# A change to a kernel

A Trainium2 kernel in Tile. Each change is traced through the code before it is run; then its result is given, and at the end why.

## The inputs

From the reference program:

~~~python
D_MODEL = 1024
BATCH = 1
SEQ = 512
DEPTH = 2
N_MIXERS = 2
N_POOL_LAYERS = (DEPTH + 1) // 2
N_ATTN_LAYERS = DEPTH // 2
ALPHA = (2.0 * DEPTH) ** 0.25
BETA = (8.0 * DEPTH) ** -0.25
LN_EPS = 1e-5
POOL_WINDOWS = (2, 4, 8, 16)
N_GROUPS = len(POOL_WINDOWS)
GROUP_W = D_MODEL // N_GROUPS
HEAD_DIM = 64
N_HEADS = D_MODEL // (2 * HEAD_DIM)
V_DIM = 2 * HEAD_DIM
D_ATTN = N_HEADS * V_DIM
Q_BLOCK = 128
NUM_BUCKETS = 32
MAX_EXACT = NUM_BUCKETS // 2
MAX_DISTANCE = 128
D_FF = ((int(math.ceil(8 * D_MODEL / 3)) + 255) // 256) * 256
kernel_name = "hybrid_pool_diffattn_deepnorm"
_drawn_inputs = setup_inputs
def setup_inputs(seed: int = 0) -> dict:
    key = jax.random.key(seed)
    ks = jax.random.split(key, 20)
    f32 = jnp.float32
    nrm = lambda k, s: jax.random.normal(k, s, f32)
    x = nrm(ks[0], (BATCH, SEQ, D_MODEL))
    pool_w = nrm(ks[1], (N_POOL_LAYERS, N_GROUPS, GROUP_W, GROUP_W)) * (GROUP_W ** -0.5) * BETA
    pool_scale = 1.0 + 0.02 * nrm(ks[2], (N_POOL_LAYERS, D_MODEL))
    w_qk = nrm(ks[3], (N_ATTN_LAYERS, D_MODEL, 2 * D_ATTN)) * (D_MODEL ** -0.5)
    w_v = nrm(ks[4], (N_ATTN_LAYERS, D_MODEL, D_ATTN)) * (D_MODEL ** -0.5) * BETA
    w_qkv = jnp.concatenate([w_qk, w_v], axis=-1)
    w_o = nrm(ks[5], (N_ATTN_LAYERS, D_ATTN, D_MODEL)) * (D_ATTN ** -0.5) * BETA
    lam_p = 0.1 * nrm(ks[6], (N_ATTN_LAYERS, 4, HEAD_DIM))
    subln_g = 1.0 + 0.02 * nrm(ks[7], (N_ATTN_LAYERS, V_DIM))
    rel_table = 0.5 * nrm(ks[8], (NUM_BUCKETS, N_HEADS))
    w_gate = nrm(ks[9], (DEPTH, D_MODEL, D_FF)) * (D_MODEL ** -0.5) * BETA
    w_up = nrm(ks[10], (DEPTH, D_MODEL, D_FF)) * (D_MODEL ** -0.5) * BETA
    w_down = nrm(ks[11], (DEPTH, D_FF, D_MODEL)) * (D_FF ** -0.5) * BETA
    ln_mix_g = 1.0 + 0.02 * nrm(ks[12], (DEPTH, D_MODEL))
    ln_mix_b = 0.02 * nrm(ks[13], (DEPTH, D_MODEL))
    ln_ffn_g = 1.0 + 0.02 * nrm(ks[14], (DEPTH, D_MODEL))
    ln_ffn_b = 0.02 * nrm(ks[15], (DEPTH, D_MODEL))
    return {"x": x, "pool_w": pool_w, "pool_scale": pool_scale, "w_qkv": w_qkv, "w_o": w_o,
            "lam_p": lam_p, "subln_g": subln_g, "rel_table": rel_table, "w_gate": w_gate,
            "w_up": w_up, "w_down": w_down, "ln_mix_g": ln_mix_g, "ln_mix_b": ln_mix_b,
            "ln_ffn_g": ln_ffn_g, "ln_ffn_b": ln_ffn_b}
def setup_inputs(seed=0):
    import zlib
    import numpy as np
    out = dict(_drawn_inputs(seed))
    spreads = {}
    factors = {'pool_scale': 8.0, 'subln_g': 8.0}
    for name, (base, spread) in spreads.items():
        noise = np.random.default_rng([zlib.crc32(name.encode()), seed]).standard_normal(out[name].shape)
        drawn = base * np.exp(spread * noise) if base else spread * noise
        out[name] = __import__('jax').numpy.asarray(drawn.astype(out[name].dtype))
    for name, factor in factors.items():
        out[name] = (out[name] * factor).astype(out[name].dtype)
    return out
~~~

## The kernel

This version passes the check below. Parts that the changes do not touch are left out, as marked.

~~~python
import math
from contextlib import ExitStack
import ml_dtypes
import numpy as np
import concourse.bass as bass
import concourse.tile as tile
from concourse import mybir
from concourse._compat import with_exitstack
from concourse.masks import make_identity
F32 = mybir.dt.float32
F32R = mybir.dt.float32r
BF16 = mybir.dt.bfloat16
AF = mybir.ActivationFunctionType
ALU = mybir.AluOpType
P = 128
S = 512
D = 1024
FF = 2816
DEPTH = 2
KB = D // P
SB = S // P
FB = FF // P
HEADS = 8
HD = 64
WINDOWS = (2, 4, 8, 16)
GW = D // 4
# ... lines 27 to 33 left out
LINE = 640
NEAR = 512
BAND = 144
OFF = [0, 128, 384, 768]
AOFF = [896, 256, 640, 0]
AW = 1408
NSC = 1280
WBUFS = 6
# ... lines 42 to 48 stand in the diff
def trunk(ctx, tc, x, wall, pscale, lam_p, subln, table, lng, lnb, band, first, onehot, out):
    nc = tc.nc
    keep = ctx.enter_context(tc.tile_pool(name="keep", bufs=1))
    ps = ctx.enter_context(tc.tile_pool(name="ps", bufs=8, space=bass.MemoryType.PSUM))
    dram = ctx.enter_context(tc.tile_pool(name="dram", bufs=1, space=bass.MemoryType.DRAM))
    def bank(name):
        return ps.tile([P, 512], F32, tag="bank", name=name)
    xt = keep.tile([P, 2, 2, KB, 256], F32R, name="xt")
    def region(name):
        return keep.tile([P, 8192], F32R, tag="region", name=name)
    pooled = region("pooled").rearrange("p (i k t) -> p i k t", i=2, k=KB)
    ph, pl = pooled[:, 0], pooled[:, 1]
    def weight_pair(name):
        return tuple(
            keep.tile([P, 1024], F32R, tag=f"w{q}", name=f"{name}{q}", bufs=WBUFS) for q in "hl"
        )
    first_pair = weight_pair("pw0")
    res = keep.tile([P, SB, D], F32, name="res")
    def load_x(s):
        for d in range(2):
            c = slice(d * 512, (d + 1) * 512)
            nc.sync.dma_start(out=res[:, s, c], in_=x[s * P : (s + 1) * P, c])
    parts = {}
# ... lines 72 to 83 stand in the diff
            nc.scalar.mul(dst_h, src, scale)
            nc.vector.scalar_tensor_tensor(
                dst_l, src, scale, dst_h.bitcast(F32), op0=ALU.mult, op1=ALU.subtract
            )
        else:
            nc.scalar.copy(dst_h, src)
            (low or nc.vector).tensor_tensor(dst_l, src, dst_h.bitcast(F32), op=ALU.subtract)
    def ready(upto, low=None):
        while divided[0] < min(upto, total):
# ... lines 93 to 95 left out
            split(h, l, raws.pop(c), low=low)
# ... lines 97 to 103 left out
        nc.tensor.matmul(acc, ah, bh, start=start, stop=False)
        nc.tensor.matmul(acc, ah, bl, start=False, stop=False)
        nc.tensor.matmul(acc, al, bh, start=False, stop=stop)
    ident = keep.tile([P, P], F32, name="ident")
    make_identity(nc, ident)
    mhalf = keep.tile([P, 1], F32, name="mhalf")
    nc.gpsimd.memset(mhalf, -0.5)
    eps_t = keep.tile([P, 1], F32, name="eps_t")
    nc.gpsimd.memset(eps_t, EPS)
    gT = keep.tile([P, 2 * DEPTH, KB], F32, name="gT")
    bT = keep.tile([P, 2 * DEPTH, KB], F32, name="bT")
    def x_at(k, lo, hi):
        if hi - lo > 256:
            return tuple(xt[:, :, i, k, :] for i in range(2))
        a = lo // 256
        return tuple(xt[:, a, i, k, lo - 256 * a : hi - 256 * a] for i in range(2))
    def wide(acc, lo, hi):
        return acc.rearrange("p (a b) -> p a b", a=2) if hi - lo > 256 else acc[:, lo:hi]
    gbs = {}
    def load_gb(n):
        gb = keep.tile([P, 2, D], F32, tag="gb", name=f"gb{n}")
        nc.sync.dma_start(out=gb[:, 0, :], in_=lng[n : n + 1, :].broadcast_to([P, D]))
        nc.sync.dma_start(out=gb[:, 1, :], in_=lnb[n : n + 1, :].broadcast_to([P, D]))
        gbs[n] = gb
    def residual(s, d, acc, scale=ALPHA):
        z = res[:, s, d * 512 : (d + 1) * 512]
        nc.vector.scalar_tensor_tensor(z, z, scale, acc, op0=ALU.mult, op1=ALU.add)
    stats = {}
    def stat(n, s, d):
        if (n, s) not in stats:
            stats[n, s] = keep.tile([P, 2, 6], F32, tag="st", name=f"st{n}_{s}", bufs=4)
        nc.vector.bn_stats(stats[n, s][:, d, :], res[:, s, d * 512 : (d + 1) * 512])
    scales = {}
    def spread_of(n, s):
        mv = keep.tile([P, 2], F32, tag="mv", name=f"mv{n}_{s}", bufs=2)
        nc.vector.bn_aggr(mv, stats.pop((n, s)))
        rs = keep.tile([P, 1], F32, tag="rs", name=f"rs{n}_{s}", bufs=2)
        nc.vector.tensor_scalar(rs, mv[:, 1:2], scalar1=EPS, scalar2=None, op0=ALU.add)
        nc.gpsimd.tensor_tensor(rs, rs, mhalf, op=ALU.pow)
        scales[n, s] = (mv, rs)
    def norm(n, s, done=None):
        if (n, s) not in scales:
            spread_of(n, s)
        mv, rs = scales.pop((n, s))
        z = res[:, s, :]
        if not done:
            nc.vector.tensor_scalar(
                z, z, scalar1=mv[:, 0:1], scalar2=rs, op0=ALU.subtract, op1=ALU.mult
            )
            return
        gb = gbs[n]
        halves = [slice(d * 512, (d + 1) * 512) for d in range(2)]
        for c in halves:
            nc.vector.scalar_tensor_tensor(
                z[:, c], z[:, c], mv[:, 0:1], gb[:, 0, c], op0=ALU.subtract, op1=ALU.mult
            )
        for c in halves:
            nc.vector.scalar_tensor_tensor(
                z[:, c], z[:, c], rs, gb[:, 1, c], op0=ALU.mult, op1=ALU.add
            )
            done(s, c)
    def affine(n, s):
        z = res[:, s, :]
        gb = gbs[n]
        nc.vector.tensor_tensor(z, z, gb[:, 0, :], op=ALU.mult)
        nc.vector.tensor_tensor(z, z, gb[:, 1, :], op=ALU.add)
    turns = {}
    def transposed(n, s):
        turns[n, s] = [bank(f"pt{n}_{s}_{i}") for i in range(2)]
        for kk in range(KB):
            nc.tensor.transpose(
                turns[n, s][kk // 4][:, kk % 4 * P : (kk % 4 + 1) * P],
# ... lines 176 to 184 stand in the diff
                    y[:, k, :],
                    pt[:, k * P : (k + 1) * P],
                    AF.Identity,
                    bias=bT[:, n, kk : kk + 1],
                    scale=gT[:, n, kk : kk + 1],
# ... lines 190 to 198 stand in the diff
        bnd = pp.tile([P, 4, BAND], BF16, name="bnd")
        nc.scalar.dma_start(out=bnd, in_=band)
        load_x(0)
        d0 = pp.tile([16, 4, 16], F32, name="d0")
        nc.scalar.dma_start(out=d0, in_=first)
        scrow = pp.tile([1, D], F32, name="scrow")
        nc.scalar.dma_start(out=scrow, in_=pscale)
        load_x(1)
# ... lines 207 to 211 left out
        tb = pp.tile([33, HEADS], F32, name="tb")
# ... lines 213 to 216 left out
        for t, src in ((gT, lng), (bT, lnb)):
            nc.sync.dma_start(out=t, in_=src.rearrange("n (k p) -> p n k", p=P))
# ... lines 219 to 225 left out
        xnh, xnl = (
            xt[:, i].rearrange("p a k s -> p (a k s)").rearrange("p (s d) -> p s d", s=SB)
            for i in range(2)
        )
        def split_x(s, d, low=None):
            c = slice(d * 512, (d + 1) * 512)
            split(xnh[:, s, c], xnl[:, s, c], res[:, s, c], low=low)
# ... lines 233 to 236 left out
        warm = bank("warm")
# ... lines 238 to 242 left out
        split(fh[:16, :, 0:16], fl[:16, :, 0:16], d0)
        split_x(0, 1)
        split(sch, scl, scrow)
        split_x(1, 0)
        nc.scalar.copy(bh[:, :, P : P + BAND], bnd)
        split_x(1, 1)
        pw = []
        def scale_weights(c):
            raw = raws[c]
            for j in range(2):
                r = raw[:, j * 512 : (j + 1) * 512].rearrange("p (k e) -> p k e", k=2)
                nc.vector.tensor_tensor(
# ... lines 255 to 257 left out
                    op=ALU.mult,
                )
        def pool_weights(c):
            h, l = weight_pair(f"pw{c}") if c else first_pair
            split(h, l, raws.pop(c))
# ... lines 263 to 274 left out
        def low(t, ks):
            for k in ks:
                g = k // 2
                o = made[0, g][:, (k % 2) * 256 : (k % 2 + 1) * 256]
                if t == 0:
                    mm(o, xk(xnh, 0, k), fh[:, g, :], start=k % 2 == 0, stop=False)
                    mm(o, xk(xnh, 0, k), fl[:, g, :], start=False, stop=False)
                    mm(o, xk(xnl, 0, k), fh[:, g, :], start=False, stop=False)
                else:
                    mm(o, xk(xnh, 1, k), bh[:, g, 0:256], start=False, stop=False)
                    mm(o, xk(xnl, 1, k), bh[:, g, 0:256], start=False, stop=k % 2 == 1)
# ... lines 286 to 303 left out
        def mixed(s, *ds):
# ... lines 305 to 307 left out
            for g in [2 * d + i for d in ds for i in range(2)]:
                h, l = pw[g // 2]
                o = acc[g // 2][:, (g % 2) * GW : (g % 2 + 1) * GW]
                for k in range(2):
                    kk = 2 * g + k
                    c0 = (g % 2) * 512 + k * GW
# ... lines 314 to 329 left out
        for g in range(4):
            made[1, g] = bank(f"pool1_{g}")
# ... lines 332 to 353 left out
        tbh = pp.tile([33, HEADS], F32R, name="tbh")
        tbl = pp.tile([33, HEADS], F32R, name="tbl")
        ohr = pp.tile([33, NEAR], F32R, name="ohr")
        split(tbh, tbl, tb)
        nc.scalar.copy(ohr, oh_)
# ... lines 359 to 361 left out
        lines_bank = bank("lines")
        mm(lines_bank[:HEADS], tbh, ohr, start=True, stop=False)
        mm(lines_bank[:HEADS], tbl, ohr, start=False, stop=True)
# ... lines 365 to 370 left out
        turned(0, 0)
        summed(2, 1)
        spread_of(0, 2)
        turned(0, 1)
# ... lines 375 to 381 left out
        line = pp.tile([HEADS, LINE], F32, name="line")
        far = pp.tile([HEADS, 1], F32, name="far")
        nc.gpsimd.memset(line[:, NEAR:], 0.0)
        nc.scalar.copy(far, lines_bank[:HEADS, NEAR - 1 :])
        nc.scalar.activation(
            line[:, :NEAR], lines_bank[:HEADS], AF.Identity, bias=far, scale=-1.0
        )
        nc.scalar.dma_start(out=lines, in_=line)
        load_gb(0)
    base = [2]
    ROWS = [slice(k, k + n) for k, n in PAIRS]
# ... lines 393 to 411 stand in the diff
            held = [fetched[0] - divided[0]]
            def fetch_item(j):
                p, i = items[j]
                w = 512 * PAIRS[i][1]
                t = keep.tile([P, 1024], F32, tag="raw", name=f"r{layer}_{j}", bufs=RAWS)[:, :w]
                src = {"P1": 0, "P2": 2, "Q3": 3}
                if p in src:
                    nc.sync.dma_start(out=t, in_=block(i, src[p]))
                else:
                    m = {"Q5": 0, "P6": 3, "P7": 1, "Q4": 2}[p]
                    nc.sync.dma_start(out=t, in_=tsum[m, i, :, :w])
                drops[j] = t
            def refill():
                while held[0] < RAWS:
                    if fetched[0] < c1:
                        fetch(fetched[0] + 1)
                    elif fetched_items[0] < len(items):
                        fetch_item(fetched_items[0])
                        fetched_items[0] += 1
# ... lines 431 to 459 stand in the diff
                for d in pair if kind == "sum" else (c,):
                    uses[d] = (kind, j)
            halves = {j: parts[c0 + j] for j in range(divided[0] - c0)}
            finished = set(halves)
# ... lines 464 to 473 stand in the diff
                    if kind == "sum":
                        tt(t, raws[pair[0]], raws[pair[1]], op=ALU.add)
                    elif kind == "cast":
                        halves[j] = weight_pair(f"g{layer}_{j}")
# ... lines 478 to 484 stand in the diff
                            raws.pop(d)
                            held[0] -= 1
            def ahead(upto):
                advance(upto)
                if upto > len(chunks):
                    prepare(upto - len(chunks), upto - len(chunks))
            def product(acc, j, lo, hi):
                h, l = halves[j]
                for k in range(KB):
                    mm3(
                        wide(acc, lo, hi),
                        (h[:, k * P : (k + 1) * P], l[:, k * P : (k + 1) * P]),
                        x_at(k, lo, hi),
                        k == 0,
                        k == KB - 1,
                    )
            def gated(f, pg, pu):
                sg = keep.tile([P, S], F32, tag="y", name=f"sg{layer}_{f}", bufs=2)
                nc.scalar.activation(sg, pg, AF.Silu)
                tt(hid[:, f, :], sg, pu, op=ALU.mult)
            def quarter(a, i, b):
# ... lines 506 to 539 stand in the diff
                yield
            terms = {}
# ... lines 542 to 595 stand in the diff
                for g in list(behind):
                    if next(g, g) is g:
                        behind.remove(g)
            def split_item(j):
                w = 512 * PAIRS[items[j][1]][1]
                h, l = (t[:, :w] for t in weight_pair(f"d{layer}_{j}"))
                split(h, l, drops.pop(j))
                made[j] = (h, l)
            def left(j):
# ... lines 605 to 607 left out
                t = xs[:, j // 2 % 4, :, o : o + m, :]
                if p in ("P7", "Q3"):
                    nc.gpsimd.dma_start(out=t.bitcast(F32), in_=ssum[:, 0 if p == "P7" else 1, :, r, :])
                else:
                    q = slice(r.start + HALF, r.stop + HALF)
                    src = {
                        "P1": hid[:, r, :256], "Q5": hid[:, r, 256:], "P6": hid[:, r, :256],
                        "P2": hid[:, q, :256], "Q4": hid[:, q, 256:],
                    }[p]
                    if p == "P6":
                        tt(src, hid[:, r, 256:], src, op=ALU.subtract)
                    split(t[:, 0], t[:, 1], src)
                made[j] += (t[:, 0], t[:, 1])
            def prepare(upto, lefts):
                while prepared[0] < min(upto, len(items)):
                    refill()
                    split_item(prepared[0])
                    held[0] -= 1
                    prepared[0] += 1
# ... lines 627 to 710 stand in the diff
                    elif p == "Q3":
                        tt(first, acc, first, op=ALU.subtract)
# ... lines 713 to 740 stand in the diff
            fetched[0] = divided[0] = c1 + FB
            def store(s, c):
                nc.sync.dma_start(out=out[s * P : (s + 1) * P, c], in_=res[:, s, c])
            def add_to(s, d, acc, scale=1.0, op=ALU.add):
                z = res[:, s, d * 512 : (d + 1) * 512]
                nc.vector.scalar_tensor_tensor(z, z, scale, acc, op0=ALU.mult, op1=op)
            def multiply(j, accs, which):
                p, i = items[j]
                wh, wl, h, l = made[j]
                first = p in ("P1", "Q5", "P2") and i == 0
                last = i == len(PAIRS) - 1
                m = PAIRS[i][1]
                for s in which:
                    for k in range(m):
                        r = slice(s * P, (s + 1) * P)
                        c = slice(k * 512, (k + 1) * 512)
                        for e, (x, y) in enumerate(((h, wh), (h, wl), (l, wh))):
                            nc.tensor.matmul(
                                accs[s], x[:, k, r], y[:, c],
                                start=first and k == 0 and e == 0,
                                stop=last and k == m - 1 and e == 2,
                                skip_group_check=True,
                            )
            tail = len(PAIRS) if final else 3
            banks = {}
            done = store if final else None
            for p in DOWN:
                j0 = DOWN.index(p) * len(PAIRS)
                if p in ("P1", "Q5", "P2"):
                    banks[p] = [bank(f"{p}_{layer}_{s}") for s in range(2)]
                accs = banks[{"P1": "P1", "Q5": "Q5", "Q3": "Q5", "P2": "P2"}.get(p, "P1")]
                together = len(PAIRS) - (tail if p == "Q4" else 0)
                for i in range(together):
                    j = j0 + i
                    prepare(j + 5, j + 4)
                    if p == "Q4":
                        if i == together - 1:
                            prepare(len(items), len(items))
                            ready(c1 + FB + 2)
# ... lines 780 to 784 left out
                    multiply(j, accs, range(2))
                for s in range(2):
                    if p == "P1":
                        add_to(s, 0, accs[s], ALPHA)
                    elif p == "Q5":
                        add_to(2 + s, 1, accs[s], ALPHA)
                    elif p == "P6":
                        add_to(s, 1, accs[s], ALPHA, op=ALU.subtract)
                    elif p == "Q3":
                        add_to(s, 1, accs[s])
                        stat(n, s, 1)
                    elif p == "P7":
                        add_to(2 + s, 1, accs[s], op=ALU.subtract)
                        stat(n, 2 + s, 1)
                    elif p == "P2":
                        add_to(s, 0, accs[s])
                        stat(n, s, 0)
                    elif p == "Q4":
# ... lines 803 to 823 left out
    def attention(late):
        n = 2
        with tc.tile_pool(name="attn", bufs=1) as ap:
# ... lines 827 to 857 left out
            whole = region("heads").rearrange("p (h i t) -> p h i t", h=HEADS, i=2)
# ... lines 859 to 928 left out
            def score_block(h, q):
                (qh, ql), (kh, kl) = qk[h, "q"], qk[h, "k"]
                mn, sm, _ = mid[h]
                w = (q + 1) * P
                wide = max(w, 256)
                accs = [bank(f"s{h}_{q}_{c}") for c in range(2)]
# ... lines 935 to 952 left out
            def combine(h, q):
                _, sm, w1 = mid[h]
# ... lines 955 to 1029 left out
            for h in range(HEADS):
# ... lines 1031 to 1039 left out
                if 0 < h <= SB:
                    affine(n - 1, h - 1)
                if h == SB + 1:
# ... lines 1043 to 1045 left out
                if h + 1 < HEADS:
                    load_bias(h + 1)
                accs = [bank(f"{nm}{h}") for nm in "qk"]
                w = take(2)
                if h == 0:
                    query(accs[0], w[0], 0, 256)
                    late()
                    query(accs[1], w[1], 0, 256)
                ready(where[0] + 1)
                query(accs[0], w[0], 256 if h == 0 else 0, 512)
                split_query(h, "q", accs[0])
                if h > 0:
                    transposed(h - 1)
                query(accs[1], w[1], 256 if h == 0 else 0, 512)
                if h == 0:
                    split_query(h, "k", accs[1])
                    start_values(1, 0)
                ready(where[0] + 2)
                if h > 0:
                    split_query(h, "k", accs[1])
# ... lines 1066 to 1071 left out
                if h == HEADS - 1:
# ... lines 1073 to 1079 left out
            combine(HEADS - 1, 3)
            ws = take(4)
            last = HEADS - 1
# ... lines 1083 to 1086 left out
            for s in range(SB):
# ... lines 1088 to 1091 left out
                for d in range(2):
                    residual(s, d, acc[d])
            ws = take(4)
            for s in range(SB):
                acc = gather(1, s, ws)
                if s == 0:
                    ready(where[0] + 1)
                for d in range(2):
# ... lines 1100 to 1115 stand in the diff
    large = MAX_EXACT + (
        np.log(nf / np.float32(MAX_EXACT)) / np.float32(math.log(MAX_DISTANCE / MAX_EXACT))
        * np.float32(NUM_BUCKETS - MAX_EXACT)
    ).astype(np.int32)
    return np.where(nn < MAX_EXACT, nn, np.minimum(large, NUM_BUCKETS - 1))
def constants():
    i = np.arange(P)[:, None]
    t = np.arange(256)[None, :]
    band = np.zeros((P, 4, BAND), np.float32)
    first = np.zeros((16, 4, 16), np.float32)
    for g, w in enumerate(WINDOWS):
# ... lines 1127 to 1130 left out
        first[:, g] = np.where((r >= 0) & (r < w), np.float32(1.0) / cnt, 0) - (r == 0)
# ... lines 1132 to 1135 left out
    return band.astype(ml_dtypes.bfloat16), first, onehot
def layout(w):
    def cols(m, width):
        k, n = m.shape
# ... lines 1140 to 1142 left out
    pieces.append(pw.reshape(2, 2, 2, P, GW).transpose(0, 3, 1, 2, 4).reshape(2, P, 1024))
    def ffn(layer):
        g = cols(w["w_gate"][layer], P)
        u = cols(w["w_up"][layer], P)
        for k in range(HALF):
            f = [k, k + HALF]
            if k in SPLIT:
                halves = [m[f][:, :, h : h + 4] for m, h in ((g, 0), (u, 0), (u, 4), (g, 4))]
                pieces.append(np.stack(halves).transpose(0, 2, 1, 3, 4).reshape(4, P, 1024))
            else:
                pieces.append(np.stack([g[f], u[f]], 1).reshape(4, P, 1024))
        d = w["w_down"][layer].reshape(2, HALF, P, 2, 512)
        for k, n in PAIRS:
            q = d[:, k : k + n].transpose(0, 3, 2, 1, 4)
            if n == 2:
                pieces.append(q.reshape(4, P, 1024))
            else:
                pieces.append(q.reshape(2, 2, P, 512).transpose(0, 2, 1, 3).reshape(2, P, 1024))
    ffn(0)
    qkv = w["w_qkv"][0]
    q = cols(qkv[:, :D], P).reshape(HEADS, P, 1024)
    k = cols(qkv[:, D : 2 * D], P).reshape(HEADS, P, 1024)
    v = cols(qkv[:, 2 * D :], 256)
    v = v.reshape(4, P, 2, 1024).transpose(0, 2, 1, 3)
    for h in range(HEADS):
        if h % 2 == 0:
            pieces.append(v[h // 2])
        pieces.append(np.stack([q[h], k[h]]))
    pieces.append(w["w_o"][0].reshape(HEADS, P, D))
    ffn(1)
    return np.ascontiguousarray(np.concatenate(pieces, 0))
def kernel(**inputs):
# ... lines 1175 to 1177 left out
    band, first, onehot = constants()
# ... lines 1179 to 1198 left out
    args = [
        nc.dram_tensor(n, a.shape, mybir.dt.from_np(a.dtype), kind="ExternalInput").ap()
        for n, a in arrays.items()
    ]
    args.append(nc.dram_tensor("out", (S, D), F32, kind="ExternalOutput").ap())
# ... lines 1204 to 1207 left out
~~~

## The check

Each version is built for the chip and then run in the instruction-level simulator with its race detector on. The run must end, and the outputs must be finite and agree with the reference within bounds. A version can fail by a data race, a semaphore race, a deadlock, NaN or inf, wrong values, a read of memory that it has not written, or a refusal by the build. The simulator fills memory that was never written with NaN and refuses most reads of bytes that still belong to an earlier tile. Tile gives a tile its slot at its first write; tiles of one tag take their slots in the order in which the code first writes them, while other ready work may be reordered; a deadlock over slots is found when the kernel is built. The race detector takes semaphore waits and drains, with what follows from them, as order. Queue order serves between TensorE's matmuls and transposes, except in the row-tile case below; on another engine it does not order a compute instruction's write after an earlier compute instruction's read, whatever the distance. It also counts as data races, when nothing orders them, two engines on one PSUM bank and 32-partition quadrant, reads included; two matmuls from different row tiles of one tiling mode into one bank and quadrant; and two Pool instructions in which different Q7 cores both read or both write the same 16 partitions, the cores being counted from each operand's start partition. A wait on an engine's compute instruction covers its earlier compute instructions. Most reads of SBUF or PSUM bytes last written under another tensor's name are refused, padding included.

## Change 1, to the kernel above

~~~diff
--- before.py
+++ after.py
@@ -42,7 +42,8 @@
 RAWS = 5
 HALF = FB // 2
 DOWN = ("P1", "Q5", "P6", "Q3", "P7", "P2", "Q4")
-SPLIT = (4, 5, 6, 7, 8, 9, 10)
+SPLIT = tuple(range(1, HALF))
+EARLY = (3, 2)
 GATE = ("P1", "Q5", "P6", "Q3", "P7", "P2", "Q4")
 PAIRS = [(0, 2), (2, 2), (4, 2), (6, 2), (8, 2), (10, 1)]
 @with_exitstack
@@ -72,12 +73,26 @@
     raws = {}
     fetched = [0]
     divided = [0]
-    total = wall.shape[0]
+    def sequence(layer):
+        early = EARLY[layer]
+        first, others = range(1, early + 1), range(early + 1, HALF)
+        return [k for p in zip(first, others) for k in p] + list(others)[early:]
+    def ffn_rows(layer, w):
+        early = range(1, EARLY[layer] + 1)
+        return (
+            [w + 4 * k + b for k in early for b in (0, 3)]
+            + [w + 4 * k + b for k in [0] + sequence(layer) for b in range(4)]
+            + list(range(w + 2 * FB, w + 3 * FB))
+        )
+    first_ffn, attn = 2, 2 + 3 * FB
+    second_ffn = attn + 4 * HEADS
+    rows = [0, 1] + ffn_rows(0, first_ffn) + list(range(attn, second_ffn)) + ffn_rows(1, second_ffn)
+    total = len(rows)
     def fetch(upto):
         while fetched[0] < min(upto, total):
             c = fetched[0]
             raws[c] = keep.tile([P, 1024], F32, tag="raw", name=f"raw{c}", bufs=RAWS)
-            nc.sync.dma_start(out=raws[c], in_=wall[c])
+            nc.sync.dma_start(out=raws[c], in_=wall[rows[c]])
             fetched[0] += 1
     def split(dst_h, dst_l, src, scale=1.0, low=None):
         if scale != 1.0:
@@ -176,9 +191,12 @@
                 res[:, s, kk * P : (kk + 1) * P],
                 ident,
             )
-    def turned(n, s):
+    def turned(n, s, kept=None):
         for i, pt in enumerate(turns.pop((n, s))):
-            y = keep.tile([P, 4, P], F32, tag="y", name=f"y{n}_{s}_{i}", bufs=2)
+            if kept:
+                y = kept[i][:, :, s % 2 * P : (s % 2 + 1) * P]
+            else:
+                y = keep.tile([P, 4, P], F32, tag="y", name=f"y{n}_{s}_{i}", bufs=2)
             for k in range(4):
                 kk = 4 * i + k
                 nc.scalar.activation(
@@ -190,9 +208,9 @@
                 )
             o = (s % 2) * P
             split(*(xt[:, s // 2, j, 4 * i : 4 * i + 4, o : o + P] for j in range(2)), y)
-    def turn(n, s):
+    def turn(n, s, kept=None):
         transposed(n, s)
-        turned(n, s)
+        turned(n, s, kept)
     lines = dram.tile([HEADS, LINE], F32, name="lines")
     ctx.enter_context(tc.manual_schedule())
     with tc.tile_pool(name="pool", bufs=1) as pp:
@@ -393,19 +411,21 @@
     def ffn(layer, late):
         n = 2 * layer + 1
         final = n == 2 * DEPTH - 1
+        early = EARLY[layer]
         c0 = base[0]
-        c1 = c0 + 2 * FB
+        cp = c0 + 2 * early
+        c1 = cp + 2 * FB
         tt = nc.vector.tensor_tensor
+        slow = nc.gpsimd.tensor_tensor
         with tc.tile_pool(name=f"ffn{layer}", bufs=1) as fp:
             hid = fp.tile([P, FB, S], F32, name=f"hid{layer}")
             xs = region(f"xs{layer}").rearrange("p (m i k t) -> p m i k t", m=4, i=2, k=4)
-            order = [k + j * HALF for k in range(HALF) for j in range(2)]
             tsum = dram.tile([4, len(PAIRS), P, 1024], F32, name=f"tsum{layer}")
             ssum = dram.tile([P, 2, 2, HALF, 256], F32, name=f"ssum{layer}")
             def block(i, b):
                 if PAIRS[i][1] == 2:
-                    return wall[c1 + 4 * i + b]
-                return wall[c1 + 20 + b // 2][:, (b % 2) * 512 : (b % 2 + 1) * 512]
+                    return wall[rows[c1] + 4 * i + b]
+                return wall[rows[c1] + 20 + b // 2][:, (b % 2) * 512 : (b % 2 + 1) * 512]
             items = [(p, i) for p in DOWN for i in range(len(PAIRS))]
             made, drops, prepared = {}, {}, [0, 0]
             fetched_items = [0]
@@ -431,29 +451,51 @@
                     else:
                         return
                     held[0] += 1
+            started = list(range(1, early + 1))
+            pairs = sequence(layer)
             chunks, index, steps = [], {}, []
             def step(kind, j):
                 if kind == "cast" and steps and steps[-1][0] == "low":
                     steps.insert(len(steps) - 1, (kind, j))
                 else:
                     steps.append((kind, j))
-            for k in range(HALF):
+            def whole_chunks(cs):
+                for c in cs:
+                    j = len(chunks)
+                    chunks.append((c, ()))
+                    step("cast", j)
+                    step("low", j)
+            def listed(j0, text):
+                for w in text.split(", "):
+                    steps.append((w[:-2], j0 + int(w[-1])))
+            whole_chunks(range(c0, cp))
+            index[0] = len(chunks)
+            whole_chunks(range(cp, cp + 4))
+            place = {k: cp + 4 + 4 * i for i, k in enumerate(pairs)}
+            slow_lows = set()
+            for k in pairs:
                 j0 = index[k] = len(chunks)
-                c = c0 + 4 * k
-                if k in SPLIT:
+                c = place[k]
+                if k in started:
+                    chunks += [(c, (c, c + 1)), (c, (c, c + 2)), (c + 2, ()), (c + 1, (c + 1, c + 2))]
+                    chunks += [(c, (c, c + 3))]
+                    listed(
+                        j0,
+                        "sum 0, cast 0, cast 2, sum 3, cast 3, low 0, sum 1, cast 1, low 2, "
+                        "low 1, sum 4, cast 4, low 3, low 4",
+                    )
+                    slow_lows |= {j0 + 2}
+                else:
                     chunks += [(c, ()), (c, (c, c + 1)), (c, (c, c + 2)), (c + 2, ())]
                     chunks += [(c + 1, (c + 1, c + 2)), (c + 3, ()), (c, (c, c + 3))]
                     step("cast", j0)
-                    for w in (
+                    listed(
+                        j0,
                         "low 0, sum 1, cast 1, sum 4, cast 3, cast 4, low 1, sum 2, cast 2, low 3, "
-                        "low 2, sum 6, cast 5, cast 6, low 4, low 5, low 6"
-                    ).split(", "):
-                        steps.append((w[:-2], j0 + int(w[-1])))
-                else:
-                    for i in range(4):
-                        chunks.append((c + i, ()))
-                        step("cast", j0 + i)
-                        step("low", j0 + i)
+                        "low 2, sum 6, cast 5, cast 6, low 4, low 5, low 6",
+                    )
+                    if k <= 2 * early:
+                        slow_lows |= {j0 + 5}
             uses = {}
             for kind, j in steps:
                 c, pair = chunks[j]
@@ -464,10 +506,10 @@
             while steps and steps[0][1] in finished:
                 steps.pop(0)
             steps = [w for w in steps if w[1] not in finished]
-            def advance(upto, strict=False):
+            def advance(upto):
                 upto = min(upto, len(chunks))
                 while not all(j in finished for j in range(upto)):
-                    kind, j = steps.pop(1 if strict and steps[0][1] >= upto else 0)
+                    kind, j = steps.pop(0)
                     c, pair = chunks[j]
                     refill()
                     t = raws[c]
@@ -478,7 +520,7 @@
                         nc.scalar.copy(halves[j][0], t)
                     else:
                         h, l = halves[j]
-                        tt(l, t, h.bitcast(F32), op=ALU.subtract)
+                        (slow if j in slow_lows else tt)(l, t, h.bitcast(F32), op=ALU.subtract)
                         finished.add(j)
                     for d in set((c,) + pair):
                         if uses[d] == (kind, j):
@@ -506,34 +548,25 @@
                 return xt[:, a, i, 4 * b : 4 * b + 4, :]
             def spare(row):
                 return hid[:, row : row + 2, :].rearrange("p r (a t) -> p (r a) t", a=2)
+            r0, r1, r2, r3 = spare(4), spare(15), spare(6), spare(17)
             def sums_of_x():
-                r0, r1, r2, r3 = spare(4), spare(15), spare(6), spare(17)
-                def whole(t, a, b):
-                    tt(t, quarter(a, 0, b).bitcast(F32), quarter(a, 1, b).bitcast(F32), op=ALU.add)
                 def high(m, t):
                     nc.scalar.copy(xs[:, m, 0], t)
                 def low(m, t):
                     tt(xs[:, m, 1], t, xs[:, m, 0].bitcast(F32), op=ALU.subtract)
-                whole(r2, 0, 0)
-                yield
-                whole(r3, 0, 1)
-                yield
-                whole(r0, 1, 0)
-                whole(r1, 1, 1)
-                yield
                 tt(r1, r0, r1, op=ALU.subtract)
                 high(0, r1)
+                yield
                 tt(r0, r2, r0, op=ALU.subtract)
                 high(2, r0)
+                low(0, r1)
                 yield
                 tt(r2, r1, r2, op=ALU.subtract)
                 high(1, r2)
-                low(0, r1)
+                low(2, r0)
                 yield
                 tt(r3, r3, r2, op=ALU.add)
                 high(3, r3)
-                low(2, r0)
-                yield
                 low(1, r2)
                 yield
                 low(3, r3)
@@ -542,54 +575,65 @@
             rows_of = hid.rearrange("p (j k) t -> p j k t", j=2)
             def term_slice(k):
                 return slice(k % 2 * 512, (k % 2 + 1) * 512)
+            def term_source(k):
+                if k < HALF - 1:
+                    c = rows[c1] + 4 * (k // 2)
+                    return wall[c : c + 4][:, :, term_slice(k)].rearrange("(j r) p t -> p j r t", j=2)
+                c = rows[c1] + 20
+                return wall[c : c + 2].rearrange("j p (r t) -> p j r t", r=2)
             def load_terms(k):
-                if k < HALF - 1:
-                    c = c1 + 4 * (k // 2)
-                    src = wall[c : c + 4][:, :, term_slice(k)].rearrange("(j r) p t -> p j r t", j=2)
-                else:
-                    src = wall[c1 + 20 : c1 + 22].rearrange("j p (r t) -> p j r t", r=2)
-                if k == 1:
-                    t = rows_of[:, :, 4:6, :]
-                elif k % 2 == 0 and k < HALF - 1:
+                if k % 2 == 0 and k < HALF - 1:
                     t = rows_of[:, :, 9:11, :]
+                elif k == 1:
+                    t = rows_of[:, :, 2:4, :]
+                elif k < 7:
+                    t = rows_of[:, :, 7:9, :]
                 else:
                     t = keep.tile([P, 2, 2, 512], F32, tag="gb", name=f"b{layer}_{k}")
+                src = term_source(k)
                 for j in range(2):
                     nc.gpsimd.dma_start(out=t[:, j], in_=src[:, j])
-                nc.gpsimd.dma_start(out=t[:, 0], in_=src[:, :, 1], accum_op=ALU.add)
                 terms[k] = t
+            def add_terms(k):
+                src = term_source(k)
+                nc.gpsimd.dma_start(out=terms[k][:, 0], in_=src[:, :, 1], accum_op=ALU.add)
             def sum_terms(k):
+                for _ in range(4 if k == HALF - 1 else 0):
+                    yield
                 t = terms.pop(k)
-                tt(t[:, 1, 1], t[:, 0, 0], t[:, 1, 1], op=ALU.add)
-                tt(t[:, 1, 0], t[:, 1, 1], t[:, 1, 0], op=ALU.add)
+                slow(t[:, 1, 1], t[:, 0, 0], t[:, 1, 1], op=ALU.add)
+                slow(t[:, 1, 0], t[:, 1, 1], t[:, 1, 0], op=ALU.add)
+                yield
                 yield
                 dst = tsum[:, k // 2, :, term_slice(k)].rearrange("(j r) p t -> p j r t", j=2)
                 for j in range(2):
                     nc.scalar.dma_start(out=dst[:, j], in_=t[:, j])
-                if k + 2 < HALF - 1 and k != 1:
-                    load_terms(k + 2)
-                if k == HALF - 2:
-                    load_terms(HALF - 1)
-            summed_rows = [0]
+                following = k + 2 if k + 2 < HALF - 1 else HALF - 1 if k == HALF - 2 else None
+                if following is None:
+                    return
+                yield
+                yield
+                load_terms(following)
+                yield
+                yield
+                yield
+                add_terms(following)
             behind = []
-            def weight_sums():
-                g = sum_terms(summed_rows[0])
-                summed_rows[0] += 1
-                next(g)
-                behind.append(g)
             def sum_hidden(k):
                 first, second = hid[:, k, :256], hid[:, k, 256:]
                 a12, a22 = hid[:, k + HALF, :256], hid[:, k + HALF, 256:]
                 u = fp.tile([P, 2, 256], F32, tag="u", name=f"u{layer}_{k}", bufs=1)
                 v = fp.tile([P, 2, 2, 256], F32R, tag="v", name=f"v{layer}_{k}", bufs=2)
-                tt(u[:, 0, :], first, second, op=ALU.subtract)
-                tt(second, second, a22, op=ALU.subtract)
-                tt(u[:, 1, :], a12, first, op=ALU.subtract)
-                tt(u[:, 1, :], u[:, 1, :], second, op=ALU.add)
+                slow(u[:, 0, :], first, second, op=ALU.subtract)
+                slow(second, second, a22, op=ALU.subtract)
+                slow(u[:, 1, :], a12, first, op=ALU.subtract)
+                slow(u[:, 1, :], u[:, 1, :], second, op=ALU.add)
+                yield
                 yield
                 nc.scalar.copy(v[:, :, 0, :], u)
                 yield
-                tt(v[:, :, 1, :], u, v[:, :, 0, :].bitcast(F32), op=ALU.subtract)
+                slow(v[:, :, 1, :], u, v[:, :, 0, :].bitcast(F32), op=ALU.subtract)
+                yield
                 yield
                 nc.scalar.dma_start(out=ssum[:, :, :, k, :], in_=v.bitcast(F32))
             def catch_up():
@@ -627,84 +671,96 @@
                 while prepared[1] < min(lefts, len(items)):
                     left(prepared[1])
                     prepared[1] += 1
-            early = 3 if layer == 0 else 2
-            accs = [(bank(f"g{layer}_{f}"), bank(f"u{layer}_{f}")) for f in range(early)]
+            def both(t):
+                return t.rearrange("p (f t) -> p f t", f=2)
+            lefts = {
+                "P1": [quarter(0, i, 0) for i in range(2)],
+                "P2": [quarter(0, i, 1) for i in range(2)],
+                "Q4": [quarter(1, i, 1) for i in range(2)],
+            }
+            for m, p in enumerate(("Q5", "P6", "P7", "Q3")):
+                lefts[p] = [xs[:, m, i] for i in range(2)]
+            def part(acc, j, p):
+                h, l = halves[j]
+                xh, xl = lefts[p]
+                for f in range(2):
+                    o = acc[:, f * 256 : (f + 1) * 256]
+                    for kk in range(4):
+                        c = slice((4 * f + kk) * P, (4 * f + kk + 1) * P)
+                        for e, (w, x) in enumerate(((h, xh), (h, xl), (l, xh))):
+                            nc.tensor.matmul(
+                                o, w[:, c], x[:, kk, :],
+                                start=p in ("P1", "Q5", "P2") and f + kk + e == 0,
+                                stop=p in ("Q4", "Q3", "P2") and (f, kk, e) == (1, 3, 2),
+                                skip_group_check=True,
+                            )
+            banks = {}
+            def pool_work():
+                def whole(t, b):
+                    slow(t, quarter(0, 0, b).bitcast(F32), quarter(0, 1, b).bitcast(F32), op=ALU.add)
+                whole(r2, 0)
+                yield
+                whole(r3, 1)
+                yield
+                add_terms(0)
+                for s in range(SB):
+                    z, gb = res[:, s, :], gbs[n - 1]
+                    slow(z, z, gb[:, 0, :], op=ALU.mult)
+                    yield
+                    slow(z, z, gb[:, 1, :], op=ALU.add)
+                    if s == 1:
+                        add_terms(1)
+                    yield
             load_terms(0)
             load_terms(1)
+            side = pool_work()
+            e = 0
+            for k in started:
+                for p in ("P1", "P2"):
+                    b = "A" if p == "P1" else "B"
+                    banks[k, b] = bank(f"{b}{layer}_{k}")
+                    part(banks[k, b], e, p)
+                    if e in late:
+                        turn(n - 1, late[e], (r0, r1))
+                    ahead(e + 6)
+                    next(side, None)
+                    e += 1
             sums = sums_of_x()
-            for lo in (0, 256):
-                for f in range(early):
+            def plain(k):
+                j = index[k]
+                for f in (k, k + HALF):
+                    a = (bank(f"g{layer}_{f}"), bank(f"u{layer}_{f}"))
                     for i in range(2):
-                        product(accs[f][i], 2 * f + i, lo, lo + 256)
-                        if not lo and (f, i) in late:
-                            late[f, i]()
-                        if not lo:
-                            advance(2 * early, True)
-                    if lo:
-                        advance(2 * f + 6)
-                        gated(order[f], *accs[f])
-                        affine(n - 1, f)
+                        product(a[i], j, 0, S)
+                        j += 1
+                        next(sums, None)
+                        ahead(j + 5)
+                        next(side, None)
+                        next(side, None)
                         catch_up()
-                        if f < 2:
-                            weight_sums()
-                            next(sums)
-                        if f == 1:
-                            behind.append(sum_hidden(0))
-            def plain(f):
-                k = f // 2
-                j = index[k] + 2 * (f % 2)
-                a = (bank(f"g{layer}_{f}"), bank(f"u{layer}_{f}"))
-                for i in range(2):
-                    product(a[i], j + i, 0, S)
-                    ahead(j + i + 5)
-                    if f >= 3:
-                        next(sums, None)
-                    catch_up()
-                gated(order[f], *a)
-                if f < SB:
-                    affine(n - 1, f)
-                if f in (3, 5, 7):
-                    weight_sums()
-                if f == 3:
-                    load_terms(3)
-                if f % 2:
-                    behind.append(sum_hidden(k))
-            def strassen(k):
+                    gated(f, *a)
+                    if f == k:
+                        behind.append(sum_terms(1))
+                behind.append(sum_hidden(k))
+            def tile_of(k, i):
+                return keep.tile([P, S], F32, tag="y", name=f"sg{layer}_{k}_{i}", bufs=2)
+            def strassen(k, following):
                 names = {"P1": "A", "P6": "A", "P7": "A", "Q4": "A", "Q5": "C", "Q3": "C", "P2": "B"}
-                banks = {b: bank(f"{b}{layer}_{k}") for b in "ACB"}
-                lefts = {
-                    "P1": [quarter(0, i, 0) for i in range(2)],
-                    "P2": [quarter(0, i, 1) for i in range(2)],
-                    "Q4": [quarter(1, i, 1) for i in range(2)],
-                }
-                for m, p in enumerate(("Q5", "P6", "P7", "Q3")):
-                    lefts[p] = [xs[:, m, i] for i in range(2)]
-                rows = hid[:, k : k + HALF + 1 : HALF, :]
-                first, second = rows[:, :, :256], rows[:, :, 256:]
-                def both(t):
-                    return t.rearrange("p (f t) -> p f t", f=2)
-                def tile_of(i):
-                    return keep.tile([P, S], F32, tag="y", name=f"sg{layer}_{k}_{i}", bufs=2)
-                for j, p in enumerate(GATE):
-                    acc = banks[names[p]]
-                    h, l = halves[index[k] + j]
-                    xh, xl = lefts[p]
-                    for f in range(2):
-                        o = acc[:, f * 256 : (f + 1) * 256]
-                        for kk in range(4):
-                            c = slice((4 * f + kk) * P, (4 * f + kk + 1) * P)
-                            for e, (w, x) in enumerate(((h, xh), (h, xl), (l, xh))):
-                                nc.tensor.matmul(
-                                    o, w[:, c], x[:, kk, :],
-                                    start=p in ("P1", "Q5", "P2") and f + kk + e == 0,
-                                    stop=p in ("Q4", "Q3", "P2") and (f, kk, e) == (1, 3, 2),
-                                    skip_group_check=True,
-                                )
-                    acc = both(acc)
-                    if p == "P1":
-                        g0 = tile_of(0)
-                        nc.scalar.copy(both(g0), acc)
-                    elif p == "Q5":
+                pair = hid[:, k : k + HALF + 1 : HALF, :]
+                first, second = pair[:, :, :256], pair[:, :, 256:]
+                todo = [p for p in GATE if k not in started or p not in ("P1", "P2")]
+                for j, p in enumerate(todo):
+                    if (k, names[p]) not in banks:
+                        banks[k, names[p]] = bank(f"{names[p]}{layer}_{k}")
+                    flat = banks[k, names[p]]
+                    part(flat, index[k] + j, p)
+                    acc = both(flat)
+                    if p == "P1" or j == 0:
+                        g0 = tile_of(k, 0)
+                        nc.scalar.copy(g0, banks[k, "A"])
+                    if k in started and j == 0:
+                        tt(g0, banks[k, "B"], g0, op=ALU.add)
+                    if p == "Q5":
                         nc.scalar.copy(second, acc)
                     elif p == "P6":
                         nc.scalar.copy(first, acc)
@@ -713,28 +769,28 @@
                     elif p == "P7":
                         tt(second, second, acc, op=ALU.subtract)
                     elif p == "P2":
-                        tt(both(g0), acc, both(g0), op=ALU.add)
-                    else:
-                        g1 = tile_of(1)
+                        tt(g0, flat, g0, op=ALU.add)
+                    elif p == "Q4":
+                        g1 = tile_of(k, 1)
                         nc.scalar.activation(both(g1), acc, AF.Silu)
                     ahead(index[k] + j + 6)
                     catch_up()
-                    if p == "P2":
+                    if p == "P2" or (k in started and p == "P6"):
                         nc.scalar.activation(g0, g0, AF.Silu)
                     elif p == "Q4":
                         tt(first, both(g0), first, op=ALU.mult)
                         tt(second, both(g1), second, op=ALU.mult)
-                if k < HALF - 1:
-                    weight_sums()
                 behind.append(sum_hidden(k))
-            f = early
-            while f < FB:
-                if f // 2 in SPLIT:
-                    strassen(f // 2)
-                    f += 2
-                else:
-                    plain(f)
-                    f += 1
+                if following < HALF:
+                    behind.append(sum_terms(following))
+            next(sums)
+            behind.append(sum_terms(0))
+            plain(0)
+            for g in (sums, side):
+                for _ in g:
+                    pass
+            for i, k in enumerate(pairs):
+                strassen(k, i + 2)
             load_gb(n)
             while behind:
                 catch_up()
@@ -1100,16 +1156,14 @@
                     residual(s, d, acc[d], 1.0)
                     stat(n, s, d)
                 spread_of(n, s)
-                if s > 0:
+                if 0 < s < 3:
                     turn(n, s - 1)
                 norm(n, s)
                 ready(where[0] + (min(s + 1, WBUFS - 4) if s < 3 else 4))
             base[0] = where[0]
-    def later(n, s):
-        return lambda: turn(n, s)
-    ffn(0, {(0, 1): later(0, 2), (1, 0): later(0, 3)})
-    attention(later(1, 3))
-    ffn(1, {(0, 1): later(2, 3)})
+    ffn(0, {1: 2, 2: 3})
+    attention(lambda: turn(1, 3))
+    ffn(1, {0: 2, 1: 3})
 def buckets(rel):
     nn = np.maximum(rel, 0)
     nf = np.maximum(nn, 1).astype(np.float32)
~~~

### Trace

1. Hunks in order.
- `SPLIT` becomes 1..10; `EARLY = (3, 2)` is new.
- `sequence`, `ffn_rows`, `rows`: DRAM rows of `wall` are fetched through a map.
- `turned` may write into `kept` slices instead of tag `y`.
- `ffn`: `cp`, `c1`, `block`; the chunk and step lists with a "started" form; `strict` dropped; some lows on Pool.
- `sums_of_x` reads r0..r3 filled elsewhere.
- `load_terms`/`add_terms`/`sum_terms`: hid rows 2:4, 7:9, 9:11 and tag `gb`; `sum_hidden` on Pool.
- Banks A and B are opened early (tag `bank`, 8 slots); `pool_work` does the affine; `strassen` has a shortened list.
- The turns at the end of attention and the late maps change.

2. Row map. Layer 0: `sequence` = 1,4,2,5,3,6,7,8,9,10. Rows: 3*2=6 early, then 11*4=44, then 22, so 72. c0=2, cp=8, c1=52, and c1+FB=74, where the attn rows start. `rows[c1]` = w+44, the first down row. Layer 1: 4+44+22=70; `attn + 4*HEADS` skips 8+16+8=32 pieces. The end is 176 = `total`. Repeated rows are DRAM reads only.

3. Is each product given its own block? `layout` stacks g0, u0, u4, g4, so rows 0 and 3 are the gate top and bottom. Early `(0, 3)` gives P1 and P2 in the order of `for p in ("P1", "P2")`. Block k=0 is stacked g0,u0,g11,u11, which `plain` consumes with f in (0,11), i in (g,u). They agree.

4. Started list. Full form: P1=c, Q5=c+(c+1), P6=that+(c+2), Q3=c+2, P7=(c+1)+(c+2), P2=c+3, Q4=P6's sum+(c+3). The started form holds Q5, P6, Q3, P7, Q4 with the same sums. In the steps, `sum 3` overwrites c+1 after `sum 0` read it; `sum 1` overwrites c after `low 0`; `sum 4` comes after `low 1`. Last uses: c at low 4, c+1 at low 3, c+2 at low 2, c+3 at sum 4. When c+3 is needed, only c and c+1 of the group are held, so five raws suffice. Chunks already divided before ffn map one to one, the first ten (layer 0) or eight (layer 1) being whole; attention's last `ready` readies four.

5. Six weight slots: can a cast wait for ever? After product q, `advance(q+6)` runs. Started local 0 needs casts 0,2,3 before low 0: live are q+1..q+5 and locals 2,3, seven in all. The seventh waits for product q+1, written later. The full list reaches seven too (casts 0,1,3,4 before low 1). Does product q+1 need anything written after that cast?
- Layer 0, q=5: q+1=6 is the first plain product. It needs the seventh bank and xt, whose turns were written at e=1,2.
- q=6: low 1 needs cast 1, the seventh live; it waits for product 7, the eighth bank.
- q=7: local 2 is finished already, so no cast. This matters, since product 8 needs a bank that `gated(0)` frees after that `ahead`.
- q=8: casts to local 4, live 9..14, six.
- Full block ahead of a started one: q+1 is Q3, then P7; their banks C and A need the ACT copies of Q5 and P6, written before `ahead`.
- Started ahead of full: again Q3 and P7, and after Q4 a new bank A with slots free.
Every forward wait is on a product whose inputs precede it. In the early loop, cast 6 before low 5 takes chunk 0's slot, and its only product is already written; dropping `strict` is covered.

6. Banks. Layer 0 holds A and B for k=1,2,3: six. During the loop the two `pt` pairs come at e=1 and e=2 with at most three open, peak seven. Plain adds two (eight), and f=11 reuses those read by `gated(0)`. Strassen 1 adds C after they free; strassen 4 adds three to the four left. It fits. Layer 1 holds four.

7. Accumulation. Started: `g0` copies A (P1), then `tt(g0, banks[k, "B"], g0)` gives P1+P2 with one PSUM input. P6 adds to A with `start` false; nothing else starts in that bank, so its bits stay set. In P1, start is only at f=kk=e=0; columns of f=1 find clear bits and overwrite, as the PSUM page of the Trainium skill describes. P7 and Q4 then extend A as in the full form. `silu(g0)` follows P6, before the multiply at Q4.

8. r0 and r1. `kept[i][:, :, s % 2 * P : ...]` is [P,4,128]; s=2 and s=3 fill both halves of [P,4,256]. Layer 0 turns at e=1,2; layer 1 at e=0,1, with attention now turning 0 and 1 only. r2 and r3 come from `whole` at the first two `next(side)`. `next(sums)` follows the loop, so nothing unwritten is read. P1 and P2 use token half 0 only, ready before.

9. Affine on Pool: does it damage a row block before its transpose? s=2 starts at the seventh side call, s=0 at the third; both late turns are written by e=2 or e=1. Tile orders the write behind the PE read. `add_terms(0)` is the third side call, ahead of `sum_terms(0)`. `add_terms(1)` is the sixth: in layer 1 that is plain's first product, before `sum_terms(1)` is appended.

10. hid rows. r0: 4,5; r1: 15,16; r2: 6,7; r3: 17,18. Term 1: 2,3,13,14; even terms: 9,10,20,21; these are disjoint. Terms 3 and 5 use 7,8,18,19, overlapping r2 and r3: is that too early? `sum_terms(1)` gets two catch-ups in plain; its fifth, the load of term 3, falls in strassen(1), after `for _ in g: pass` drained `sums`. Term 1 is stored at its third call, before strassen 2 or 3 writes rows 2,3. Term 5 is done at position 4; block 7 is position 6. Term 8 is summed in position 7; block 9 is position 8.

11. Term chain. A generator needs eight calls to reach `add_terms(following)`. From 3: five calls at position 2, the eighth at position 3, third product; `sum_terms(5)` is appended after that. From 4: the eighth at position 4's first product; `sum_terms(6)` is appended at its end. From 9: load 10 at position 8, add at position 9's first product; `sum_terms(10)` idles four calls, so it pops afterwards and stores at product seven. Item fetches by then reach Q5 pairs about 0 to 2, stored long before. Tag `gb` goes 7, 9, 10, then `load_gb(n)`, and `pool_work` was drained before 7.

12. Pool operands are all SBUF, all starting at partition 0, so cores keep their partitions. Pool waits only on earlier-written work. `u` (one slot) is released by call 4 and the next begins after at least five. Names: `banks` is rebound after its last use and `pair` no longer hides `rows`. Some code of `ready` and of the base update is left out.

13. Weighing: no fault followed to an end. The riskiest new access is `load_terms(3)` over r2/r3, closed by the drain of `sums` before strassen; next is the seventh live weight tile, closed by product q+1 having all its inputs earlier. Three more blocks per layer in the seven-product form cost a little rounding. The forecast is a pass, with deadlock as the main remainder.

Verdict before the run: it passes the check (chance of passing: 77 in 100).

### Result

The version passed the check. It also gave the right result on a Trainium2 chip.

## Why change 1 passed

A near version read memory that it had not written, or went out of bounds:

~~~text
RuntimeError: Attempt to read data for sbuf tensor xs0_530 (id: 70) accessed memory that's potentially conflicting with
  - pooled_64 (line 59, id: 7)
~~~

From that version to this one:

~~~diff
--- before.py
+++ after.py
@@ -599,4 +599,6 @@
                 nc.gpsimd.dma_start(out=terms[k][:, 0], in_=src[:, :, 1], accum_op=ALU.add)
             def sum_terms(k):
+                for _ in range(4 if k == HALF - 1 else 0):
+                    yield
                 t = terms.pop(k)
                 slow(t[:, 1, 1], t[:, 0, 0], t[:, 1, 1], op=ALU.add)
@@ -739,5 +741,5 @@
                     gated(f, *a)
                     if f == k:
-                        behind.append(sum_terms(0))
+                        behind.append(sum_terms(1))
                 behind.append(sum_hidden(k))
             def tile_of(k, i):
@@ -780,8 +782,14 @@
                         tt(second, both(g1), second, op=ALU.mult)
                 behind.append(sum_hidden(k))
-                behind.append(sum_terms(following))
+                if following < HALF:
+                    behind.append(sum_terms(following))
+            next(sums)
+            behind.append(sum_terms(0))
             plain(0)
+            for g in (sums, side):
+                for _ in g:
+                    pass
             for i, k in enumerate(pairs):
-                strassen(k, i + 1)
+                strassen(k, i + 2)
             load_gb(n)
             while behind:
~~~

The easiest place to break was the low half of the fourth sum, `xs[:, 3, 1]`. Before `strassen` reads it, it is written only by `low(3, r3)`, in the fifth resumption of `sums_of_x`. `strassen(1)` reads it at Q3, its third product, because `lefts["Q3"]` is `xs[:, 3, i]`.

`plain(0)` resumes `sums` once per product, four times in all. The added `next(sums)` before it makes five, so `low(3, r3)` is emitted just after the last product of `plain(0)`. The added loop over `(sums, side)` would also have guaranteed this, but here it finds no instruction left to emit.

The near version had neither. Its four resumptions ended at `high(3, r3)` and `low(1, r2)`, and `low(3, r3)` was never traced. `xs0` and `pooled` are both `region` tiles of one tag, so those bytes still carried `pooled`. That matches the refused read of `xs0_530` against `pooled_64`. The message does not name the read; the `(h, xl)` matmul of Q3 is the likely one.

The deciding rule comes from the message and the check: most reads of SBUF or PSUM bytes last written under another tensor's name are refused. The other lines that differ reschedule the term sums; no printed run isolates them.

The trace in hindsight. The forecast was right. Step 13 names the right neighbourhood, and its "closed by the drain of `sums` before strassen" holds as a guarantee, but it credits a loop that has no work left. The fifth and last working resumption is reached by `next(sums)` plus four in `plain(0)`, so the drain emits nothing. Step 10's order, the load of term 3 after that loop, holds as well. Step 8 closed the reads of r0 to r3 but never counted the writes of `xs`, the fault of the near version.

The recounts hold: 176 rows, seven live weight tiles, at most seven banks in the early loop, eight calls per term chain. The pass settles step 13's remaining doubt over deadlock. Step 12 notes left-out code of `ready` and the base update. Step 11's fetch position, "about 0 to 2", is an estimate.

To carry over. When a change moves the resumptions of a generator that emits instructions, count its yields against the resumptions made before the first read of each tile it fills, down to the last low half. A drain loop protects only what is still unemitted at that point.
